# A change to a kernel

A Trainium2 kernel in raw Bass. Each change is traced through the code before it is run; then its result is given, and at the end why.

## The inputs

From the reference program:

~~~python
D_MODEL = 2048
BATCH = 1
SEQ = 256
DEPTH = 1
GDN_HEAD_DIM = 128
GDN_HEADS = D_MODEL // GDN_HEAD_DIM
GDN_WIDTH = GDN_HEADS * GDN_HEAD_DIM
CONV_K = 4
CHUNK = 64
SWA_HEAD_DIM = 64
SWA_Q_HEADS = D_MODEL // SWA_HEAD_DIM
SWA_KV_HEADS = SWA_Q_HEADS // 8
SWA_Q_WIDTH = SWA_Q_HEADS * SWA_HEAD_DIM
SWA_KV_WIDTH = SWA_KV_HEADS * SWA_HEAD_DIM
WINDOW = 128
N_BRANCH = 2
D_FF = 4 * D_MODEL
PROJ_SIZES = (3 * GDN_WIDTH, GDN_WIDTH, GDN_HEADS, GDN_HEADS, SWA_Q_WIDTH, SWA_KV_WIDTH, SWA_KV_WIDTH, N_BRANCH * D_MODEL)
D_IN = 3 * GDN_WIDTH + GDN_WIDTH + 2 * GDN_HEADS + SWA_Q_WIDTH + 2 * SWA_KV_WIDTH + N_BRANCH * D_MODEL
NORM_EPS = 1e-6
kernel_name = "hybrid_gdn_swa_gated_parallel_trunk"
_drawn_inputs = setup_inputs
def setup_inputs(seed: int = 0) -> dict:
    key = jax.random.key(seed)
    ks = jax.random.split(key, 16)
    f32 = jnp.float32
    nrm = lambda k, shape, scale: jax.random.normal(k, shape, f32) * scale
    dt = jnp.exp(jax.random.uniform(ks[5], (DEPTH, GDN_HEADS), f32, np.log(1e-3), np.log(1e-1)))
    return {
        "x": jax.random.normal(ks[0], (BATCH, SEQ, D_MODEL), f32),
        "norm1_g": 1.0 + nrm(ks[1], (DEPTH, D_MODEL), 0.02),
        "w_in": nrm(ks[2], (DEPTH, D_MODEL, D_IN), D_MODEL ** -0.5),
        "conv_w": nrm(ks[3], (DEPTH, CONV_K, 3 * GDN_WIDTH), CONV_K ** -0.5),
        "a_log": jnp.log(jax.random.uniform(ks[4], (DEPTH, GDN_HEADS), f32, 1.0, 16.0)),
        "dt_bias": dt + jnp.log(-jnp.expm1(-dt)),
        "gdn_norm_g": 1.0 + nrm(ks[6], (DEPTH, GDN_HEAD_DIM), 0.02),
        "attn_sinks": nrm(ks[7], (DEPTH, SWA_Q_HEADS), 0.5),
        "w_branch_gdn": nrm(ks[8], (DEPTH, GDN_WIDTH, D_MODEL), GDN_WIDTH ** -0.5),
        "w_branch_swa": nrm(ks[9], (DEPTH, SWA_Q_WIDTH, D_MODEL), SWA_Q_WIDTH ** -0.5),
        "w_out": nrm(ks[10], (DEPTH, D_MODEL, D_MODEL), D_MODEL ** -0.5),
        "norm2_g": 1.0 + nrm(ks[11], (DEPTH, D_MODEL), 0.02),
        "w_ff_up": nrm(ks[12], (DEPTH, D_MODEL, D_FF), D_MODEL ** -0.5),
        "w_ff_down": nrm(ks[13], (DEPTH, D_FF, D_MODEL), D_FF ** -0.5),
        "final_norm_g": 1.0 + nrm(ks[14], (D_MODEL,), 0.02),
    }
def setup_inputs(seed=0):
    import zlib
    import numpy as np
    out = dict(_drawn_inputs(seed))
    spreads = {}
    factors = {'norm1_g': 4.347,
     'gdn_norm_g': 8.0,
     'attn_sinks': 142.203,
     'norm2_g': 12.745,
     'final_norm_g': 21.416}
    for name, (base, spread) in spreads.items():
        noise = np.random.default_rng([zlib.crc32(name.encode()), seed]).standard_normal(out[name].shape)
        drawn = base * np.exp(spread * noise) if base else spread * noise
        out[name] = jnp.asarray(drawn.astype(out[name].dtype))
    for name, factor in factors.items():
        out[name] = (out[name] * factor).astype(out[name].dtype)
    return out
~~~

## The kernel

This version passes the check below. Parts that the changes do not touch are left out, as marked.

~~~python
from contextlib import ExitStack
import concourse.bass as bass
from concourse import mybir
import numpy as np
ALU = mybir.AluOpType
ACT = mybir.ActivationFunctionType
F32 = mybir.dt.float32
F32R = mybir.dt.float32r
U32 = mybir.dt.uint32
AX_X = mybir.AxisListType.X
P = 128
T = 256
NT = T // P
D = 2048
KT = D // P
DFF = 4 * D
NB = 512
HG = 4
NG = 4
C = 64
NCH = T // C
U = NT * HG
HQ = 8
CK = 2
CPO = KT // CK
RING = 4
AHEAD = 3
EPS = 1e-6
NEG = -3.0e38
LEVELS = 5
OUT_SWA = 4 * NG
OUT_MIX1 = OUT_SWA + 5
OUT_MIX2 = OUT_MIX1 + 8
OUT_WO = OUT_MIX2 + 8
OUT_FF = OUT_WO + 4
# ... lines 36 to 65 left out
SP_K, SP_Q, SP_V, SP_O, SP_DIST = (0, 3), (5, 7), (14, 16), (36, 38), 4
STEPS, HALVES = 64, 128
PAIRS, QUADS = HQ // 2, HQ // 4
SWA_MIXED, SWA_TURN = (2, 18), (13, 29)
Q = 32
UP_T, UP_HI, UP_LO = range(0, 8), 10, 13
# ... lines 72 to 77 stand in the diff
            return where.enter_context(nc.sbuf_tensor(name, shape, dt))
        def sem(name):
            return ctx.enter_context(nc.semaphore(name))
        masks = sb("masks_sb", [P, 4 * P + 16 * C])
# ... lines 82 to 86 left out
        raw = sb("raw", [P, RING, CK * NB])
        w_hi = sb("w_hi", [P, RING, CK * NB], F32R)
        w_lo = sb("w_lo", [P, RING, CK * NB], F32R)
# ... lines 90 to 93 left out
        vs = sb("vs", [P, NT, 4 * C])
        with ExitStack() as first:
            wba = sb("wba", [P, 2 * NB], F32R, first)
        with ExitStack() as mixers:
            og_hi = sb("og_hi", [P, KT, T], F32R, mixers)
            og_lo = sb("og_lo", [P, KT, T], F32R, mixers)
            with ExitStack() as gdn:
# ... lines 101 to 107 left out
                mats = sb("mats", [P, 7, U, C], where=gdn)
                solve = sb("solve", [P, U, 2, C], where=gdn)
                S = sb("S", [P, HG, P], where=gdn)
                scall = sb("scall", [P, 9 * 32], where=gdn)
                scg = sb("scg", [P, 9 * U], where=gdn)
                cwg = sb("cwg", [P, 3, HG, 4], where=gdn)
                rg = sb("rg", [P, 5, 8], where=gdn)
            with ExitStack() as swa:
                os_hi = sb("os_hi", [P, KT, T], F32R, swa)
                os_lo = sb("os_lo", [P, KT, T], F32R, swa)
                gb = sb("gb", [P, NT, NB], where=swa)
                qTs = sb("qTs", [P, 4, T], where=swa)
# ... lines 120 to 126 stand in the diff
                esink = sb("esink", [P, HQ, 2], where=swa)
        with ExitStack() as mlp:
            act_hi = sb("act_hi", [P, 32, T], F32R, mlp)
            act_lo = sb("act_lo", [P, 32, T], F32R, mlp)
            rbuf = sb("rbuf", [P, 2, NT, NB], where=mlp)
            nat = sb("nat", [P, NT, D], where=mlp)
            fgain = sb("fgain_sb", [P, D], where=mlp)
        acc = ctx.enter_context(nc.psum_tensor("acc", [P, 2, NT, NB], F32))
        J = ctx.enter_context(nc.psum_tensor("J", [P, 4, NB], F32))
        ident, tri, chunk_ones, ones = (masks[:, i * P:(i + 1) * P] for i in range(4))
        (tri64, eye64, upi, up, nlow1, nup1, *levels) = (
            masks[:, 4 * P + i * C:4 * P + (i + 1) * C] for i in range(16))
        up_level, low_level = levels[:LEVELS], levels[LEVELS:]
        fronts = [a[:, 12:16].rearrange("p a t -> p (a t)").bitcast(F32) for a in (og_hi, og_lo)]
        bounce = [nc.dram_tensor(f"bounce{i}", (P, NT * NB), F32, kind="Internal").ap() for i in range(2)]
# ... lines 142 to 147 stand in the diff
        conv_w = colp[:, 0:192].rearrange("p (k n c) -> p k n c", k=3, c=4)
        gain_cols = (colp[:, 192:192 + KT], None, colp[:, 192 + KT:192 + 2 * KT])
        gdn_gain = colp[:, 224:225]
        chunk_sel = colp[:, 225:227]
# ... lines 152 to 229 left out
        ident_in, colp_in = sem("ident_in"), sem("colp_in")
        first_in = [sem(f"first_in{c}") for c in range(2)]
        first_hi, first_lo, first_turn = (sem(n) for n in ("first_hi", "first_lo", "first_turn"))
        params_in, x_in, x_back, raw_in = sem("params_in"), [sem(f"x_in{i}") for i in range(5)], [sem(f"x_back{i}") for i in range(4)], [sem(f"raw_in{i}") for i in range(RING)]
        hi_ready, lo_ready, chunk_used = sem("hi_ready"), sem("lo_ready"), sem("chunk_used")
        ssq_x, sum_link, sum_ready, half_ready, r_x = (
            sem(n) for n in ("ssq_x", "sum_link", "sum_ready", "half_ready", "r_x"))
        turn_T, turn_hi, turn_lo = sem("turn_T"), sem("turn_hi"), sem("turn_lo")
        wba_ready, ba_done, baT_ready, ba_T, ba_link, ba_act = (
            sem(n) for n in ("wba_ready", "ba_done", "baT_ready", "ba_T", "ba_link", "ba_act"))
        g_ready, decay_done, sc_ready = sem("g_ready"), sem("decay_done"), sem("sc_ready")
        rawg_done, cw_ready, par_ready = sem("rawg_done"), sem("cw_ready"), sem("par_ready")
        front_out, front_in, front_T = sem("front_out"), sem("front_in"), sem("front_T")
        k_T32, k_out, k_in, q_T32, q_out, q_in = (sem(n) for n in ("k_T32", "k_out", "k_in", "q_T32", "q_out", "q_in"))
        v_T32, v_out, v_in, o_T32, o_out, o_in = (sem(n) for n in ("v_T32", "v_out", "v_in", "o_T32", "o_out", "o_in"))
        conv_0, conv_tap, tanh_done, silu_done = (
            sem(n) for n in ("conv_0", "conv_tap", "tanh_done", "silu_done"))
        vb_done, nsq_done, nssq_done, nr_link, nr_done, norm_done = (
            sem(n) for n in ("vb_done", "nsq_done", "nssq_done", "nr_link", "nr_done", "norm_done"))
        inv_link, beta_done, beta_rows = sem("inv_link"), sem("beta_done"), sem("beta_rows")
        nq_done = sem("nq_done")
        rows_rhs, rows_done, arg_done, exp_done, mask_done = (
            sem(n) for n in ("rows_rhs", "rows_done", "arg_done", "exp_done", "mask_done"))
        kk_done, kqp_done, kqm_done, at_ready, x0_link, xu_link, u0_ready, bt_ready, vpass, w_ready, zpass, inv_done, solve_set = (
            sem(n) for n in ("kk_done", "kqp_done", "kqm_done", "at_ready", "x0_link", "xu_link", "u0_ready", "bt_ready", "vpass", "w_ready", "zpass", "inv_done", "solve_set"))
        qt_done, qt_copied = sem("qt_done"), sem("qt_copied")
        s_ready, p1_done, rh_done, p2_done, vo_done, vq_done, o_done, p3_done = (
            sem(n) for n in ("s_ready", "p1_done", "rh_done", "p2_done", "vo_done", "vq_done", "o_done", "p3_done"))
        osq_done, ossq_done, or_done, on_done, og_hi_done, og_lo_done = (
            sem(n) for n in ("osq_done", "ossq_done", "or_done", "on_done", "og_hi_done", "og_lo_done"))
        kv_a, kv_d, kv_T, kT_done, sq_a, sq_d = (sem(n) for n in ("kv_a", "kv_d", "kv_T", "kT_done", "sq_a", "sq_d"))
# ... lines 261 to 266 stand in the diff
        relu_done, relu_sq, up_T, act_hi_done, act_lo_done = (
            sem(n) for n in ("relu_done", "relu_sq", "up_T", "act_hi_done", "act_lo_done"))
        x_added, y_dve, y_act, y_out = sem("x_added"), sem("y_dve"), sem("y_act"), sem("y_out")
        half_used, half_added, nat_ready, nat_link = (sem(n) for n in ("half_used", "half_added", "nat_ready", "nat_link"))
        block = ctx.enter_context(nc.Block())
        @block.sync
        def _(sp):
            def x_part(n):
                cols = X_COLS[n]
                sp.dma_start(xres[:, :, cols], x[:, :, cols]).then_inc(x_in[n], 16)
            for c in range(2):
                x_part(c)
                sp.dma_start(raw[:, c, 0:NB], weights[c][:, 0:NB]).then_inc(first_in[c], 16)
                sp.dma_start(raw[:, c, NB:], weights[c][:, NB:]).then_inc(raw_in[c], 16)
            for c in range(2, RING):
                x_part(c)
                sp.dma_start(raw[:, c], weights[c]).then_inc(raw_in[c], 16)
            x_part(RING)
            def front_write(k):
                w, n = divmod(k, 3)
                sp.wait_ge(rawg_done, 4 * w + n + 1)
                if k > 1:
                    sp.wait_ge(front_T, k - 1)
                sp.dma_start(bounce[k % 2], slot(n)).then_inc(front_out, 16)
            def front_read(k):
                sp.wait_ge(front_out, 16 * (k + 1))
                if k:
                    sp.wait_ge(front_T, k)
                if k > 2 and k % 3 == ITEM_Q:
                    sp.wait_ge(vb_done, k // 3)
# ... lines 297 to 301 left out
            def quarters(dst, kept, done):
                for to in range(P // Q):
                    sp.dma_start(dst[to * Q:(to + 1) * Q].rearrange("i (r f) -> i r f", r=P // Q),
                                 kept.rearrange("(r i) (p f) -> i p r f", i=Q, p=P // Q)[:, to]).then_inc(done, 16)
            def turn_back(c, g):
                if c == SP_K[0]:
                    sp.wait_ge(k_T32, g + 1)
                    sp.dma_start(k_bounce, slot(ITEM_K)).then_inc(k_out, 16)
                if c == SP_K[1]:
                    sp.wait_ge(k_out, 16 * (g + 1))
                    quarters(k_rows, k_bounce, k_in)
                if c == SP_Q[0]:
                    sp.wait_ge(q_T32, g + 1)
                    sp.dma_start(q_bounce, slot(ITEM_Q)).then_inc(q_out, 16)
                if c == SP_Q[1]:
                    sp.wait_ge(q_out, 16 * (g + 1))
                    if g:
                        sp.wait_ge(nsq_done, 2 * g)
                    quarters(q_rows, q_bounce, q_in)
                if c == SP_V[0]:
                    sp.wait_ge(v_T32, g + 1)
                    sp.dma_start(v_bounce, slot(ITEM_V)).then_inc(v_out, 16)
                if c == SP_V[1]:
                    sp.wait_ge(v_out, 16 * (g + 1))
                    quarters(v_rows, v_bounce, v_in)
                if c == SP_O[0]:
                    sp.wait_ge(o_T32, g + 1)
                    sp.dma_start(o_bounce, o_turning).then_inc(o_out, 16)
                if c == SP_O[1]:
                    sp.wait_ge(o_out, 16 * (g + 1))
                    if g < NG - 1:
                        sp.wait_ge(silu_done, 4 * g + 6)
                    quarters(o_rows(g), o_bounce, o_in)
            def groups(a, b):
                for c in range(a, b):
                    for g in range(NG):
                        turn_back(c - 4 * CPO * (g + 1), g)
                    for n in range(3):
                        for w in range(NG):
                            if c == 4 * CPO * w + SP_OUT[n]:
                                front_write(3 * w + n)
                            if c == 4 * CPO * w + SP_BACK[n]:
                                front_read(3 * w + n)
                    sp.wait_ge(lo_ready, c - RING + 1)
                    sp.dma_start(raw[:, c % RING], weights[c]).then_inc(raw_in[c % RING], 16)
            def stream(a, b):
                with sp.Fori(a, b) as q:
                    for i in range(RING):
                        sp.wait_ge(lo_ready, RING * q + (i - RING + 1))
                        sp.dma_start(raw[:, i], weights[bass.ds(RING * q + i, 1)].rearrange(
                            "a p n -> p (a n)")).then_inc(raw_in[i], 16)
            first_swa = OUT_MIX1 * CPO // RING
# ... lines 354 to 360 stand in the diff
                for n, w in enumerate(Y_DVE):
                    sp.wait_ge(y_dve, len(Y_DVE) * t + n + 1)
                    sp.dma_start(out[:, t, w], nat[:, t, w]).then_inc(y_out, 16)
            sp.wait_ge(y_out, 16 * (len(Y_DVE) + len(Y_ACT)) * NT)
        @block.tensor
        def _(pe):
            mm, tr = nc.tensor.matmul, nc.tensor.transpose
            def product(par, t, aT_hi, aT_lo, c, k, first, last):
                kt = c * CK + k
                w, tok, o = slice(k * NB, (k + 1) * NB), slice(t * P, (t + 1) * P), acc[:, par, t]
                mm(o, aT_hi[:, kt, tok], w_hi[:, c % RING, w], start=first, stop=False)
                mm(o, aT_hi[:, kt, tok], w_lo[:, c % RING, w], start=False, stop=False)
                return mm(o, aT_lo[:, kt, tok], w_hi[:, c % RING, w], start=False, stop=last)
            def by_halves(c0, par, aT_hi, aT_lo, nch):
                for t in range(NT):
                    for c in range(nch - RING, nch):
                        if t == 0:
                            pe.wait_ge(lo_ready, c0 + (c + 1))
# ... lines 379 to 381 left out
            def opening():
# ... lines 383 to 394 left out
                for c in range(2):
# ... lines 396 to 409 left out
                    pe.wait_ge(lo_ready, c + 1)
# ... lines 411 to 413 left out
            def output(c0, par, aT_hi, aT_lo, free, jobs=None, nch=CPO, h0=0, before=None, end=None, fine=None, begin=0):
                for c in range(begin, nch if end is None else end):
                    if before:
                        before(c)
                    pe.wait_ge(lo_ready, c0 + (c + 1))
# ... lines 419 to 467 left out
            def gdn_step(s, g):
                if s == PE_ROWS:
# ... lines 470 to 472 left out
                    mm(J[:, 2], chunk_ones, mat(M_B0), start=True, stop=True).then_inc(rows_done, 1)
# ... lines 474 to 496 left out
                for c in range(NCH):
# ... lines 498 to 521 left out
                    if s == PE_P3[c]:
# ... lines 523 to 525 left out
                        for m in range(2):
                            for par in range(2):
                                r = rows(par)
                                ins = mm(s_new(2 * m + par), kn3[r, 2 * c + m], VO[r, m * P:(m + 1) * P], start=True, stop=True)
                        ins.then_inc(p3_done, 1)
            def turn_q(j):
                pe.wait_ge(sq_a, j + 1)
                pe.wait_ge(sq_d, j + 1)
                for m in range(HG):
                    for t in range(NT):
                        ins = tr(J[:, m, (2 + t) * P:(3 + t) * P],
                                 xres[:, t, j * NB + m * P:j * NB + (m + 1) * P], ident)
# ... lines 538 to 551 stand in the diff
                for a in range(2):
                    for pb in range(2):
                        r = slice(pb * C, pb * C + C)
                        mm(J[:, 2 * a + pb, 0:P], qTs[r, 2 * q + a, 0:P], kT[r, j, 0:P], start=True, stop=True)
                        ins = mm(J[:, 2 * a + pb, P:3 * P], qTs[r, 2 * q + a, P:T], kT[r, j], start=True, stop=True)
                ins.then_inc(score_done, 1)
            def turn_probs():
                for a in range(2):
                    for t in range(NT):
                        for pb in range(2):
                            ins = tr(J[:, 2 * t + a, pb * P:(pb + 1) * P], prob[:, 2 * a + pb, t * P:(t + 1) * P], ident)
                ins.then_inc(p_T, 1)
            def swa_step(h, j):
                if j == 0 and h == 0:
                    turn_q(0)
                for q in range(QUADS):
                    n = QUADS * j + q
# ... lines 569 to 583 stand in the diff
                    pe.wait_ge(wba_ready, 2)
                    for kt in range(KT):
                        w = slice(kt * 64, (kt + 1) * 64)
                        o = J[0:64, 1, 0:T]
                        mm(o, wba[:, w], hT_hi[:, kt, :], start=(kt == 0), stop=False)
                        ins = mm(o, wba[:, w], hT_lo[:, kt, :], start=False, stop=(kt == KT - 1))
                    ins.then_inc(ba_done, 1)
                if h == 21:
                    pe.wait_ge(baT_ready, 1)
                    for t in range(NT):
                        for i in range(2):
                            ins = mm(J[:, 0, t * 32:(t + 1) * 32], baT[:, t * P:(t + 1) * P], eye64[0:64, i * 32:(i + 1) * 32],
# ... lines 596 to 642 left out
            for n in range(5):
                output((OUT_SWA + n) * CPO, n % 2, hT_hi, hT_lo, free5[n], kv_step, h0=16 * n,
# ... lines 645 to 650 left out
            def mix1(j):
                c0 = j * (2 * CPO) + OUT_MIX1 * CPO
                output(c0, 1, hT_hi, hT_lo, [(gate_done, j)], lambda h: swa_step(h, j), h0=0)
                output(c0 + CPO, 0, og_hi, og_lo, [(sq_a, 4), (sq_d, 4), (merged, j)], lambda h: swa_step(h, j), h0=16)
            for j in range(4):
# ... lines 656 to 662 stand in the diff
                       None if j else last_values)
                output(c0 + CPO, 0, os_hi, os_lo, [(merged, j + 4), (os_lo_done, 4 * QUADS)])
            for i in range(4):
                free = [(gate_done, 8)] if i == 0 else [(merged, 8)] if i == 1 else [(x_added, i - 1)]
                output((OUT_WO + i) * CPO, 1 - i % 2, og_hi, og_lo, free,
# ... lines 668 to 691 left out
        def _(act):
            A = nc.scalar.activation
            def split(q, k):
# ... lines 695 to 697 left out
                act.wait_ge(raw_in[slot], 16 * (q + (dq + 1)))
                if not isinstance(q, int) or RING * q + k > RING - 1:
                    act.wait_ge(chunk_used, RING * q + (k - RING + 1))
                A(w_hi[:, slot], raw[:, slot], ACT.Copy).then_inc(hi_ready, 1)
# ... lines 702 to 745 left out
            def norm_squares(g):
                act.wait_ge(k_in, 16 * (P // Q) * (g + 1))
# ... lines 748 to 752 left out
            def q_squares(g):
                act.wait_ge(q_in, 16 * (P // Q) * (g + 1))
# ... lines 755 to 757 left out
            def gdn_step(h, g):
# ... lines 759 to 790 left out
                if h == ACT_VB:
                    act.wait_ge(v_in, 16 * (P // Q) * (g + 1))
# ... lines 793 to 820 left out
                for c in range(NCH):
                    if h == ACT_VO[c]:
                        act.wait_ge(p2_done, NCH * g + (c + 1))
                        A(VO[:, 0:2 * P], J[:, 1, 0:2 * P], ACT.Copy).then_inc(vo_done, 1)
                        if c == 0:
                            A(vU[:, 0:2 * P], J[:, 3, 0:2 * P], ACT.Copy).then_inc(o_done, 1)
                        else:
                            A(VO[:, 2 * P:4 * P], J[:, 3, 0:2 * P], ACT.Copy).then_inc(vq_done, 1)
# ... lines 829 to 835 left out
            def og_step(h, g):
                if g >= 0 and h == OG_AT[g]:
                    act.wait_ge(o_in, 16 * (P // Q) * (g + 1))
                    for b in range(2):
                        for par in range(2):
                            ins = A(og_head(og_hi, g, 2 * b + par), o_turned(g, b, par), ACT.Copy, scale=gdn_gain)
                        ins.then_inc(og_hi_done, 1)
            def take_q(j):
                act.wait_ge(q_T, j + 1)
                A(qTs[:, 0:2].rearrange("p a (t q) -> p a t q", t=NT), spare(0).rearrange("p a (t q) -> p a t q", t=NT),
# ... lines 846 to 854 stand in the diff
                    take_q(0)
                for i in range(PAIRS):
                    n, a = divmod(PAIRS * j + i, 2)
# ... lines 858 to 864 stand in the diff
                            A(prob[:, w, P:2 * P], sbuf_s[:, w, P:2 * P], ACT.Exp, bias=negm[:, s, 1:2],
                              accum_out=lsum[:, s, 1:2])
                            ins = A(esink[:, s], negm[:, s], ACT.Exp, bias=sinks[:, j * HQ + s:j * HQ + s + 1])
# ... lines 868 to 882 stand in the diff
            act.wait_ge(half_ready, 1)
            A(part[:, 0, 0:1], stat[:, 4:5], ACT.Copy)
            def first_split(c, k, landed, done):
                w = slice(k * NB, (k + 1) * NB)
                act.wait_ge(landed, 16)
                A(w_hi[:, c, w], raw[:, c, w], ACT.Copy).then_inc(done, 1)
# ... lines 889 to 891 left out
            first_split(0, 1, raw_in[0], hi_ready)
            first_split(1, 0, first_in[1], first_hi)
            first_split(1, 1, raw_in[1], hi_ready)
# ... lines 895 to 899 left out
            def decay_step(h):
# ... lines 901 to 907 left out
                if h == 17:
                    act.wait_ge(params_in, 64)
                    A(wba_hi, w_ba_sb, ACT.Copy).then_inc(wba_ready, 1)
# ... lines 911 to 929 left out
            def read(q_end, ops):
                def f():
                    act.wait_ge(chunk_used, RING * q_end)
                    ops()
                return f
            def window(q0, jobs):
                for n in range(4):
                    def ops(n=n):
                        if q0 == 0 and n == 0:
                            act.wait_ge(r_x, 3)
                        if q0:
                            act.wait_ge((k_out, q_out, v_out, silu_done)[n], (4 if n == ITEM_Z else 16) * (q0 // CPO))
# ... lines 942 to 954 left out
                    output(q0 + n * (CPO // RING), jobs, read(q0 + (n + 1) * (CPO // RING), ops), h0=16 * n,
                           turned=0 if q0 == 0 and n == 0 else None)
# ... lines 957 to 977 left out
            for n in range(5):
                def ops(n=n):
                    if n == 0:
# ... lines 981 to 984 left out
                        A(vs[:, 0], acc[:, 0, 0, T:2 * T], ACT.Copy, scale=row_scale(0, 0)).then_inc(kv_a, 1)
# ... lines 986 to 999 left out
            def mix1(j):
                q = j * 4 + OUT_MIX1 * 2
                output(q, lambda h: swa_step(h, j), read(q + 2, gate(1, j)), h0=0)
                output(q + 2, lambda h: swa_step(h, j), lambda: None, h0=16)
            for j in range(4):
# ... lines 1005 to 1011 stand in the diff
                output(q + 2, None, lambda: None)
            def add_squares(n, first, dst):
                def job(h):
                    if h == 4 and n:
# ... lines 1016 to 1030 left out
            def up_job(p, kt, cnt):
                def job(h):
                    if h == UP_HI:
                        act.wait_ge(up_T, cnt)
                        A(act_hi[:, bass.ds(kt, 4), :], turned_up(p).rearrange("p (a t) -> p a t", a=4), ACT.Copy).then_inc(act_hi_done, 1)
# ... lines 1036 to 1053 left out
            for t in range(NT):
# ... lines 1055 to 1060 left out
                for i, w in enumerate(Y_ACT):
                    if i:
                        act.wait_ge(nat_link, 2 * t + 1)
                    A(nat[:, t, w], nat[:, t, w], ACT.Copy, scale=row_scale(2, t)).then_inc(y_act, 1)
# ... lines 1065 to 1067 left out
        def _(dve):
            V = nc.vector
            tt, ts, stt = V.tensor_tensor, V.tensor_scalar, V.scalar_tensor_tensor
            def split(q, k):
# ... lines 1072 to 1074 left out
                dve.wait_ge(hi_ready, RING * q + (k + 1))
                tt(w_lo[:, slot], raw[:, slot], w_hi[:, slot].bitcast(F32), ALU.subtract).then_inc(lo_ready, 1)
# ... lines 1077 to 1085 left out
            def turn(k, i):
                hi, lo = (og_hi, og_lo) if k == 1 else (hT_hi, hT_lo)
# ... lines 1088 to 1123 left out
            def take_front(n, g):
                k = 3 * g + n
                dve.wait_ge(front_in, 16 * 8 * (k + 1))
                V.transpose(front(n).rearrange("p m (b j) -> p b m j", j=Q),
                            fronts[n % 2].rearrange("p (b m i) -> p b m i", m=HG, i=Q)).then_inc(front_T, 1)
            def back_turn(a, n, done):
                V.transpose(slot(n).rearrange("p (r u i) -> p r u i", r=P // Q, u=U),
                            a.rearrange("p (u r j) -> p r u j", r=P // Q, u=U)).then_inc(done, 1)
            def gdn_step(h, g):
                if h == DVE_CW:
                    V.tensor_copy(cwg[:], conv_w[:, :, bass.ds(g * HG, HG), :]).then_inc(cw_ready, 1)
# ... lines 1135 to 1170 left out
                if h == DVE_ROWS:
                    dve.wait_ge(rows_done, g + 1)
                    tt(mat(M_V), J[:, 2].rearrange("p (u c) -> p u c", u=U), wide(scu(DCOL), C), ALU.subtract).then_inc(x0_link, 1)
# ... lines 1174 to 1176 left out
                if h == DVE_NK:
# ... lines 1178 to 1180 left out
                    V.reciprocal(rg[:, 4], rg[:, 0]).then_inc(inv_link, 1)
# ... lines 1182 to 1220 left out
                for c in range(NCH):
# ... lines 1222 to 1237 left out
                    if h == DVE_S[c]:
                        dve.wait_ge(p3_done, 3 * g + (c + 1))
                        if c == 0:
                            V.tensor_copy(S[:, 0::2], J[:, 2, 0:2 * P].rearrange("p (m e) -> p m e", m=2))
                            V.tensor_copy(S[:, 1::2], J[:, 1, 2 * P:4 * P].rearrange("p (m e) -> p m e", m=2)).then_inc(s_ready, 1)
# ... lines 1243 to 1258 left out
                if h == DVE_OT:
                    dve.wait_ge(on_done, g + 1)
                    V.transpose(o_turning.rearrange("p (q u j) -> p q u j", q=P // Q, u=U),
                                vU.rearrange("p (u q i) -> p q u i", q=P // Q, u=U)).then_inc(o_T32, 1)
            def og_step(h, g):
                if g >= 0 and h == OG_AT[g]:
                    for b in range(2):
                        dve.wait_ge(og_hi_done, 2 * g + (b + 1))
                        for par in range(2):
                            hi, lo = (og_head(o, g, 2 * b + par) for o in (og_hi, og_lo))
                            for a in range(2):
                                ins = stt(out=lo[:, :, a], in0=o_turned(g, b, par)[:, :, a], scalar=gdn_gain,
                                          in1=hi[:, :, a].bitcast(F32), op0=ALU.mult, op1=ALU.subtract)
                        ins.then_inc(og_lo_done, 1)
            def take_q(j):
                dve.wait_ge(q_T, j + 1)
# ... lines 1275 to 1285 stand in the diff
                for i in range(PAIRS):
                    pair, a = slice(2 * i, 2 * i + 2), i % 2
                    two = slice(2 * a, 2 * a + 2)
                    if h == BIAS[i]:
                        dve.wait_ge(score_done, QUADS * j + i // 2 + 1)
                        if i == 0:
                            dve.wait_ge(dist_in, 16)
                        if PAIRS * j + i > 1:
                            dve.wait_ge(exps_done, PAIRS * j + i - 1)
                        for pb in range(2):
                            ins = stt(out=sbuf_s[:, 2 * a + pb], in0=dist[:, 0:3 * P],
                                      scalar=slopes[:, j * HQ + 2 * i + pb:j * HQ + 2 * i + pb + 1],
                                      in1=J[:, 2 * a + pb, 0:3 * P], op0=ALU.mult, op1=ALU.add)
                        ins.then_inc(bias_done, 1)
                        dve.wait_ge(bias_done, PAIRS * j + (i + 1))
                        tt(sbuf_s[:, two, P:2 * P], sbuf_s[:, two, P:2 * P], sbuf_s[:, two, 2 * P:3 * P], ALU.max).then_inc(pick_link, 1)
                        dve.wait_ge(pick_link, PAIRS * j + (i + 1))
                        V.tensor_reduce(rmax[:, pair], sbuf_s[:, two, 0:2 * P].rearrange("p s (a k) -> p s a k", a=2), AX_X,
                                        ALU.max).then_inc(max_link, 1)
                        dve.wait_ge(max_link, PAIRS * j + (i + 1))
# ... lines 1306 to 1308 left out
                for i in range(PAIRS):
                    pair, a = slice(2 * i, 2 * i + 2), i % 2
                    if h == PNORM[i]:
                        dve.wait_ge(exps_done, PAIRS * j + (i + 1))
                        tt(lsum[:, pair], lsum[:, pair], esink[:, pair], ALU.add).then_inc(l_link, 1)
                        dve.wait_ge(l_link, j * HQ + (2 * i + 1))
                        V.reciprocal(lsum[:, pair], lsum[:, pair]).then_inc(l_link, 1)
                        dve.wait_ge(l_link, j * HQ + (2 * i + 2))
                        for pb in range(2):
                            for t, keys in ((0, slice(0, P)), (1, slice(P, 2 * P))):
                                ins = ts(prob[:, 2 * a + pb, keys], prob[:, 2 * a + pb, keys], lsum[:, 2 * i + pb, t:t + 1], None,
                                         ALU.mult)
# ... lines 1321 to 1339 stand in the diff
                dve.wait_ge(sum_link, k + 1)
                ts(stat[:, 0:2], stat[:, 0:2], 1.0 / D, EPS, ALU.mult, ALU.add).then_inc(sum_ready, 1)
            def turn_last(k, then=None):
                def job(h):
# ... lines 1344 to 1348 left out
            def quarter(dst, src, n):
                to, at = divmod(n, P // Q)
                return V.transpose(
# ... lines 1352 to 1366 left out
            def first_split(c, k, ready, done):
                w = slice(k * NB, (k + 1) * NB)
                dve.wait_ge(ready, c + 1)
                tt(w_lo[:, c, w], raw[:, c, w], w_hi[:, c, w].bitcast(F32), ALU.subtract).then_inc(done, 1)
            def first_block(c, k, done):
                kt = c * CK + k
                dve.wait_ge(turn_hi, c + 1)
                stt(out=hT_lo[:, kt, :], in0=J[:, c, k * T:(k + 1) * T], scalar=gain_cols[0][:, kt:kt + 1],
                    in1=hT_hi[:, kt, :].bitcast(F32), op0=ALU.mult, op1=ALU.subtract).then_inc(done, 1)
# ... lines 1376 to 1388 left out
            def decay_step(h):
                if h == 15:
                    row_sums(0)
                if h == 17:
                    dve.wait_ge(wba_ready, 1)
                    tt(wba_lo, w_ba_sb, wba_hi.bitcast(F32), ALU.subtract).then_inc(wba_ready, 1)
                if h == 20:
                    dve.wait_ge(ba_done, 1)
                    V.tensor_copy(baT, J[0:64, 1, 0:T]).then_inc(baT_ready, 1)
# ... lines 1398 to 1417 left out
                if h == 32:
                    dve.wait_ge(ba_act, 5)
                    dve.wait_ge(ba_link, 5)
                    tt(flat(K_DEC), J[:, 1, 32:64], flat(DCOL), ALU.subtract).then_inc(ba_link, 1)
                    V.memset(S[:, 0:2], 0.0).then_inc(og_lo_done, 2)
                    V.memset(S[:, 2:4], 0.0).then_inc(o_done, NCH)
# ... lines 1424 to 1438 left out
            def read(q_end, ops):
                def f():
                    dve.wait_ge(chunk_used, RING * q_end)
# ... lines 1442 to 1462 left out
            for n in range(5):
                def ops(n=n):
                    if n == 0:
# ... lines 1466 to 1469 left out
                        ts(vs[:, 1], acc[:, 0, 1, T:2 * T], row_scale(0, 1), None, ALU.mult).then_inc(kv_d, 1)
# ... lines 1471 to 1474 left out
                output(q, last_step, read(q + CPO // RING, ops), h0=16 * n)
            for j in range(4):
                q = j * 4 + OUT_MIX1 * 2
# ... lines 1478 to 1481 left out
                        ins = stt(out=xres[:, t, bass.ds(j * NB, NB)], in0=gb[:, t], scalar=1.0, in1=acc[:, 0, t],
                                  op0=ALU.add, op1=ALU.mult)
                    ins.then_inc(merged, 1)
                output(q, lambda h, j=j: swa_step(h, j), lambda: None, h0=0)
# ... lines 1486 to 1492 stand in the diff
                    dve.wait_ge(gate_done, j + 5)
                    for t in range(NT):
                        ins = stt(out=gb[:, t], in0=gb[:, t], scalar=1.0, in1=acc[:, 0, t], op0=ALU.add, op1=ALU.mult)
                    ins.then_inc(merge_link, 1)
# ... lines 1497 to 1524 left out
            def up_job(p, kt, cnt):
                def job(h):
# ... lines 1527 to 1533 left out
                    if h == UP_LO:
                        dve.wait_ge(act_hi_done, cnt)
                        tt(act_lo[:, bass.ds(kt, 4), :], turned_up(p).rearrange("p (a t) -> p a t", a=4), act_hi[:, bass.ds(kt, 4), :].bitcast(F32),
                           ALU.subtract).then_inc(act_lo_done, 1)
# ... lines 1538 to 1556 left out
            V.tensor_reduce(stat[:, 0:2], part[:, :, 0:3], AX_X, ALU.add).then_inc(sum_link, 1)
# ... lines 1558 to 1577 left out
        def _(pool):
# ... lines 1579 to 1583 left out
            pool.wait_ge(lo_ready, 4)
# ... lines 1585 to 1593 left out
            def group(g):
# ... lines 1595 to 1598 left out
                tt(mat(M_B0), wide(scu(G), C), over(tri64, U), ALU.mult).then_inc(rows_rhs, 1)
# ... lines 1600 to 1604 left out
                tt(mat(M_B0), wide(scu(BETA), C), over(eye64, U), ALU.mult).then_inc(rows_rhs, 1)
                pool.wait_ge(mask_done, 5 * g + 3)
                tt(mat(M_U), mat(M_B1), over(nup1, U), ALU.mult).then_inc(mask_done, 1)
                tt(mat(M_V), mat(M_V), wide(scu(BETA), C), ALU.mult).then_inc(mask_done, 1)
# ... lines 1609 to 1620 left out
            for b in range(4):
                pool.wait_ge(turn_T, CPO + 2 * b + 2)
# ... lines 1623 to 1651 left out
def distances():
    q, k = np.arange(P)[:, None], np.arange(P)[None, :]
    own = np.where(q >= k, k - q, NEG)
    prev = np.where(k > q, k - q - P, NEG)
    return np.concatenate([own, prev, own, q <= k], axis=1).astype(np.float32)
def kernel(**inputs):
# ... lines 1658 to 1667 left out
    stream = []
# ... lines 1669 to 1710 left out
~~~

## The check

Each version is built for the chip and then run in the instruction-level simulator with its race detector on. The run must end, and the outputs must be finite and agree with the reference within bounds. A version can fail by a data race, a semaphore race, a deadlock, NaN or inf, wrong values, a read of memory that it has not written, or a refusal by the build. The simulator fills memory that was never written with NaN and refuses most reads of bytes that still belong to an earlier tile. The race detector takes semaphore waits and drains, with what follows from them, as order. Queue order serves between TensorE's matmuls and transposes, except in the row-tile case below; on another engine it does not order a compute instruction's write after an earlier compute instruction's read, whatever the distance. It also counts as data races, when nothing orders them, two engines on one PSUM bank and 32-partition quadrant, reads included; two matmuls from different row tiles of one tiling mode into one bank and quadrant; and two Pool instructions in which different Q7 cores both read or both write the same 16 partitions, the cores being counted from each operand's start partition. A wait on an engine's compute instruction covers its earlier compute instructions. Most reads of SBUF or PSUM bytes last written under another tensor's name are refused, padding included.

## Change 1, to the kernel above

~~~diff
--- before.py
+++ after.py
@@ -72,6 +72,8 @@
 PAIR_T, PAIR_HI, PAIR_LO = range(0, 8), (10, 12), (12, 14)
 BIAS, EXPS, PNORM = (2, 5, 18, 21), (4, 7, 20, 23), (8, 11, 24, 27)
 OS_HI, OS_LO = (8, 24), (9, 25)
+CUT, LAST_QUAD = (26, 10), 4 * (HQ // 4) - 1
+SP_PROB = (14, 17)
 def hybrid_trunk(nc, x, weights, w_ba, colp_d, rowp_d, masks_d, dist_d, fgain_d, out):
     with ExitStack() as ctx:
         def sb(name, shape, dt=F32, where=ctx):
@@ -120,7 +122,9 @@
                 dist = sb("dist_sb", [P, 4 * P], where=swa)
                 sbuf_s = sb("sbuf_s", [P, 4, 3 * P], where=swa)
                 prob = sb("prob", [P, 4, 2 * P], where=swa)
-                probT = sb("probT", [P, 4, 3 * P], where=swa)
+                probT = sb("probT", [P, 4, 2 * P], where=swa)
+                prob32 = sb("prob32", [P, 8 * P], where=swa)
+                keyed = sb("keyed", [P, 8 * P], where=swa)
                 rmax = sb("rmax", [P, HQ, 2], where=swa)
                 negm = sb("negm", [P, HQ, 2], where=swa)
                 lsum = sb("lsum", [P, HQ, 2], where=swa)
@@ -142,6 +146,9 @@
         q_acc, q_tanh = (xres[:, t, KT * C:].rearrange("p (h t) -> p h t", h=HG) for t in range(NT))
         k_bounce, q_bounce, v_bounce, o_bounce = (
             nc.dram_tensor(f"{i}_bounce", (P, U * P), F32, kind="Internal").ap() for i in "kqvo")
+        p_bounce = nc.dram_tensor("p_bounce", (P, 8 * P), F32, kind="Internal").ap()
+        keyed_q = keyed[:].rearrange("k (r w t i) -> k w t r i", r=P // Q, w=4, t=NT)
+        last_cut = prob32[:].rearrange("k (w n) -> k w n", w=4)
         k_rows, q_rows = (xres[:, t, 0:U * P] for t in range(NT))
         k_tanh, v_rows = k_rows.rearrange("p (h t) -> p h t", h=HG), fronts[1]
         o_turning = vb[:].rearrange("p t n -> p (t n)")
@@ -261,6 +268,7 @@
         dist_in, q_T, qT_a, qT_d = (sem(n) for n in ("dist_in", "q_T", "qT_a", "qT_d"))
         score_done, bias_done, pick_link, max_link, negm_done, exps_done = (
             sem(n) for n in ("score_done", "bias_done", "pick_link", "max_link", "negm_done", "exps_done"))
+        p_T32, p_out, p_in = sem("p_T32"), sem("p_out"), sem("p_in")
         p_T, pT_copied, own_cut, prev_cut, pv_done, l_link, prob_done = (sem(n) for n in ("p_T", "pT_copied", "own_cut", "prev_cut", "pv_done", "l_link", "prob_done"))
         os_hi_done, os_lo_done = sem("os_hi_done"), sem("os_lo_done")
         gate_done, merged, merge_link = sem("gate_done"), sem("merged"), sem("merge_link")
@@ -354,7 +362,22 @@
             groups(RING, RING * first_swa + SP_DIST)
             sp.wait_ge(og_lo_done, 2 * NG + 2)
             sp.dma_start(dist[:], dist_d).then_inc(dist_in, 16)
-            stream(first_swa + SP_DIST // RING, OUT_FF * CPO // RING)
+            def turn_probs(c):
+                for n in range(LAST_QUAD):
+                    if c == CPO * n + SP_PROB[0]:
+                        sp.wait_ge(p_T32, n + 1)
+                        sp.dma_start(p_bounce, prob32[:]).then_inc(p_out, 16)
+                    if c == CPO * n + SP_PROB[1]:
+                        sp.wait_ge(p_out, 16 * (n + 1))
+                        if n:
+                            sp.wait_ge(pv_done, n)
+                        quarters(keyed, p_bounce, p_in)
+            first_mixed, last_mixed = OUT_MIX1 * CPO, OUT_MIX2 * CPO + 2 * RING
+            for c in range(RING * first_swa + SP_DIST, last_mixed):
+                turn_probs(c - first_mixed)
+                sp.wait_ge(lo_ready, c - RING + 1)
+                sp.dma_start(raw[:, c % RING], weights[c]).then_inc(raw_in[c % RING], 16)
+            stream(last_mixed // RING, OUT_FF * CPO // RING)
             sp.dma_start(fgain[:], fgain_d).then_inc(dist_in, 16)
             stream(OUT_FF * CPO // RING, N_CHUNKS // RING)
             for t in range(NT):
@@ -538,14 +561,26 @@
                 ins.then_inc(q_T, 1)
             def values(n):
                 j = n // QUADS
-                pe.wait_ge(pT_copied, n + 1)
+                if n < LAST_QUAD:
+                    pe.wait_ge(p_in, 16 * (P // Q) * (n + 1))
+                else:
+                    pe.wait_ge(pT_copied, 1)
                 pe.wait_ge(prev_cut, n + 1)
+                pe.wait_ge(os_lo_done, min(n, LAST_QUAD - 1))
+                at = 3 * P if n < LAST_QUAD else 2 * P
                 for a in range(2):
                     for t in range(NT):
                         for s in range(t + 1):
                             for pb in range(2):
-                                ins = mm(J[pb * C:(pb + 1) * C, 2 * a + t, 3 * P:4 * P], vs[:, s, j * C:(j + 1) * C],
-                                         probT[:, 2 * a + pb, (t + s) * P:(t + s + 1) * P], start=(s == 0), stop=(s == t))
+                                w = 2 * a + pb
+                                o = J[pb * C:(pb + 1) * C, 2 * a + t, at:at + P]
+                                if n == LAST_QUAD:
+                                    turned = last_cut[:, w, s * P:(s + 1) * P] if t else prob[:, w, 0:P]
+                                elif t:
+                                    turned = probT[:, w, s * P:(s + 1) * P]
+                                else:
+                                    o, turned = o.rearrange("d (r i) -> d r i", i=Q), keyed_q[:, w, 0]
+                                ins = mm(o, vs[:, s, j * C:(j + 1) * C], turned, start=(s == 0), stop=(s == t))
                 ins.then_inc(pv_done, 1)
             def scores(n):
                 j, q = divmod(n, QUADS)
@@ -569,15 +604,20 @@
                     if h == SWA_MIXED[q]:
                         pe.wait_ge(qT_a, j + 1)
                         pe.wait_ge(qT_d, j + 1)
+                        if n > 1:
+                            values(n - 2)
                         if n:
-                            values(n - 1)
+                            pe.wait_ge(bias_done, 2 * n)
                         scores(n)
                     if h == SWA_TURN[q]:
-                        pe.wait_ge(prob_done, 2 * n + 2)
-                        pe.wait_ge(os_lo_done, n)
-                        if q == QUADS - 1 and j < 3:
+                        if n == LAST_QUAD:
+                            pe.wait_ge(prob_done, 2 * n + 2)
+                            pe.wait_ge(os_lo_done, n - 1)
+                            turn_probs()
+                        elif q == QUADS - 1:
+                            pe.wait_ge(bias_done, 2 * n + 2)
+                            pe.wait_ge(os_lo_done, n - 1)
                             turn_q(j + 1)
-                        turn_probs()
             def decay_step(h):
                 if h == 19:
                     pe.wait_ge(params_in, 64)
@@ -656,7 +696,8 @@
                 mix1(j)
             def last_values(h):
                 if h == SWA_MIXED[0]:
-                    values(4 * QUADS - 1)
+                    values(LAST_QUAD - 1)
+                    values(LAST_QUAD)
             for j in range(4):
                 c0 = j * (2 * CPO) + OUT_MIX2 * CPO
                 output(c0, 1, hT_hi, hT_lo, [(gate_done, j + 4)],
@@ -846,9 +887,12 @@
                   ACT.Copy).then_inc(qT_a, 1)
             def take_values(n):
                 act.wait_ge(pv_done, n + 1)
-                act.wait_ge(bias_done, min(2 * n + 4, 4 * PAIRS))
+                act.wait_ge(bias_done, min(2 * n + 6, 4 * PAIRS))
+                if n == LAST_QUAD - 1:
+                    act.wait_ge(pv_done, n + 2)
+                at = 3 * P if n < LAST_QUAD else 2 * P
                 for a in range(2):
-                    ins = A(os_hi[:, 2 * n + a].rearrange("p (t q) -> p t q", t=NT), J[:, 2 * a:2 * a + 2, 3 * P:4 * P], ACT.Copy)
+                    ins = A(os_hi[:, 2 * n + a].rearrange("p (t q) -> p t q", t=NT), J[:, 2 * a:2 * a + 2, at:at + P], ACT.Copy)
                 ins.then_inc(os_hi_done, 1)
             def swa_step(h, j):
                 if j == 0 and h == 0:
@@ -858,7 +902,7 @@
                     if h == EXPS[i]:
                         act.wait_ge(negm_done, PAIRS * j + (i + 1))
                         if n:
-                            act.wait_ge(p_T, n)
+                            act.wait_ge(p_T32, n)
                         for pb in range(2):
                             s, w = 2 * i + pb, 2 * a + pb
                             A(prob[:, w, 0:P], sbuf_s[:, w, 0:P], ACT.Exp, bias=negm[:, s, 0:1], accum_out=lsum[:, s, 0:1])
@@ -868,15 +912,14 @@
                         ins.then_inc(exps_done, 1)
                 for q in range(QUADS):
                     n = QUADS * j + q
-                    if h == OS_HI[q] and n:
-                        take_values(n - 1)
+                    if h == OS_HI[q] and n > 1:
+                        take_values(n - 2)
                     if h == SWA_TURN[q]:
-                        act.wait_ge(p_T, n + 1)
-                        if n:
-                            act.wait_ge(pv_done, n)
-                        A(probT[:, :, 0:P].rearrange("p (a b) q -> p a b q", a=2),
-                          J[:, 0:2, 0:2 * P].rearrange("p a (b q) -> p a b q", b=2), ACT.Copy).then_inc(pT_copied, 1)
-                        if q == QUADS - 1 and j < 3:
+                        if n == LAST_QUAD:
+                            act.wait_ge(p_T, 1)
+                            A(prob[:, :, 0:P].rearrange("p (a b) q -> p a b q", a=2),
+                              J[:, 0:2, 0:2 * P].rearrange("p a (b q) -> p a b q", b=2), ACT.Copy).then_inc(pT_copied, 1)
+                        elif q == QUADS - 1:
                             take_q(j + 1)
             act.dma_start(masks[:, 0:P], masks_d[:, 0:P]).then_inc(ident_in, 16)
             act.dma_start(colp[:, 192:], colp_d[:, 192:]).then_inc(colp_in, 16)
@@ -1005,7 +1048,8 @@
                 mix1(j)
             def last_values(h):
                 if h == OS_HI[0]:
-                    take_values(4 * QUADS - 1)
+                    take_values(LAST_QUAD - 1)
+                    take_values(LAST_QUAD)
             for j in range(4):
                 q = j * 4 + OUT_MIX2 * 2
                 output(q, turn_pair(1, j - 1) if j else last_values, read(q + 2, gate(1, j + 4)))
@@ -1275,11 +1319,23 @@
                 V.tensor_copy(qTs[:, 2:4].rearrange("p a (t q) -> p a t q", t=NT),
                               spare(1).rearrange("p a (t q) -> p a t q", t=NT)).then_inc(qT_d, 1)
             def take_values(n):
-                dve.wait_ge(os_hi_done, n + 1)
+                dve.wait_ge(os_hi_done, n + 1 if n < LAST_QUAD - 1 else LAST_QUAD + 1)
                 for a in range(2):
                     hi, lo = (o[:, 2 * n + a].rearrange("p (t q) -> p t q", t=NT) for o in (os_hi, os_lo))
-                    ins = tt(lo, J[:, 2 * a:2 * a + 2, 3 * P:4 * P], hi.bitcast(F32), ALU.subtract)
+                    at = 3 * P if n < LAST_QUAD else 2 * P
+                    ins = tt(lo, J[:, 2 * a:2 * a + 2, at:at + P], hi.bitcast(F32), ALU.subtract)
                 ins.then_inc(os_lo_done, 1)
+            def cut_step(n):
+                if 0 <= n < LAST_QUAD:
+                    dve.wait_ge(p_in, 16 * (P // Q) * (n + 1))
+                    if n:
+                        dve.wait_ge(pv_done, n)
+                    turned = keyed_q[:, :, 1]
+                    prev, cut = (probT[:, :, i * P:(i + 1) * P].rearrange("p w (r i) -> p w r i", i=Q) for i in range(2))
+                    own = dist[:, 3 * P:4 * P].rearrange("p (r i) -> p r i", i=Q).unsqueeze(1).broadcast_to([P, 4, P // Q, Q])
+                    tt(cut, turned, own, ALU.mult).then_inc(own_cut, 1)
+                    dve.wait_ge(own_cut, n + 1)
+                    tt(prev, turned, cut, ALU.subtract).then_inc(prev_cut, 1)
             def swa_step(h, j):
                 if j == 0 and h == 0:
                     take_q(0)
@@ -1321,19 +1377,28 @@
                         ins.then_inc(prob_done, 1)
                 for q in range(QUADS):
                     n = QUADS * j + q
-                    if h == OS_LO[q] and n:
-                        take_values(n - 1)
+                    if h == OS_LO[q] and n > 1:
+                        take_values(n - 2)
                     if h == SWA_TURN[q]:
-                        dve.wait_ge(p_T, n + 1)
-                        dve.wait_ge(pv_done, n)
-                        turned = J[:, 2:4, 0:2 * P].rearrange("p a (b q) -> p a b q", b=2)
-                        cut = probT[:].rearrange("p (a b) q -> p a b q", a=2)
-                        own = dist[:, 3 * P:4 * P].unsqueeze(1).unsqueeze(1).broadcast_to([P, 2, 2, P])
-                        tt(cut[:, :, :, 2 * P:3 * P], turned, own, ALU.mult).then_inc(own_cut, 1)
-                        dve.wait_ge(own_cut, n + 1)
-                        tt(cut[:, :, :, P:2 * P], turned, cut[:, :, :, 2 * P:3 * P], ALU.subtract).then_inc(prev_cut, 1)
-                        if q == QUADS - 1 and j < 3:
-                            take_q(j + 1)
+                        if n == LAST_QUAD:
+                            dve.wait_ge(p_T, 1)
+                            dve.wait_ge(p_out, 16 * n)
+                            turned = J[:, 2:4, 0:2 * P].rearrange("p a (b q) -> p a b q", b=2)
+                            cut = last_cut.rearrange("p (a b) q -> p a b q", a=2)
+                            own = dist[:, 3 * P:4 * P].unsqueeze(1).unsqueeze(1).broadcast_to([P, 2, 2, P])
+                            tt(cut[:, :, :, P:2 * P], turned, own, ALU.mult).then_inc(own_cut, 1)
+                            dve.wait_ge(own_cut, n + 1)
+                            tt(cut[:, :, :, 0:P], turned, cut[:, :, :, P:2 * P], ALU.subtract).then_inc(prev_cut, 1)
+                        else:
+                            dve.wait_ge(prob_done, 2 * n + 2)
+                            if n:
+                                dve.wait_ge(p_out, 16 * n)
+                            V.transpose(prob32[:].rearrange("p (r u i) -> p r u i", r=P // Q, u=8),
+                                        prob[:].rearrange("p w n -> p (w n)").rearrange("p (u r j) -> p r u j", r=P // Q, u=8)).then_inc(p_T32, 1)
+                            if q == QUADS - 1:
+                                take_q(j + 1)
+                    if h == CUT[q]:
+                        cut_step(n if q == 0 else n - 2)
             def row_sums(k):
                 dve.wait_ge(ssq_x, 4 * k + 8)
                 V.tensor_reduce(stat[:, 0:2], part[:, :, 0:4], AX_X, ALU.add).then_inc(sum_link, 1)
@@ -1486,7 +1551,8 @@
                 output(q + 2, lambda h, j=j: swa_step(h, j), read(q + 4, merge), h0=16)
             def last_values(h):
                 if h == OS_LO[0]:
-                    take_values(4 * QUADS - 1)
+                    take_values(LAST_QUAD - 1)
+                    take_values(LAST_QUAD)
             for j in range(4):
                 q = j * 4 + OUT_MIX2 * 2
                 def merge(j=j):
~~~

### Trace

1. The hunks, in order.
- Constants: `CUT = (26, 10)`, `LAST_QUAD` = 7, `SP_PROB = (14, 17)`.
- SBUF: probT shrinks from 4×3P to 4×2P; prob32 and keyed are new, 4 KiB per partition each.
- DRAM: p_bounce; beside it the views keyed_q of keyed and last_cut of prob32, both in SBUF.
- Semaphores: p_T32, p_out, p_in.
- SP: turn_probs(c) joins an unrolled chunk loop, and `stream` starts later.
- PE: values(n) gets new waits and sources, runs two quads late, and quad 7 lands at column 2P; SWA_MIXED, SWA_TURN and last_values change.
- ACT: take_values, the EXPS wait, the SWA_TURN copy into prob for quad 7 only, and last_values.
- DVE: take_values, cut_step, the SWA_TURN transpose, last_values.

2. Is the permutation right? Each 32×32 transpose gives prob32[32b+x, r, u, y] = prob[32b+y, u, 32r+x], with u = 2w+t. `quarters` sets keyed[32·to+i, r, f] = p_bounce[32r+i, to, f], which is prob[query 32r+y, u, key 32·to+i]. keyed_q's `(r w t i)` matches that with key on the partition. The four quarters fill all 128 rows and 1024 columns, so keyed has no unwritten byte.

3. Cut and product. The fourth block of dist is `q <= k`, read as key ≤ query, so `cut` is the own part at columns P:2P and `prev` is at 0:P. `probT[:, w, s * P:...]` pairs s=0 with prev and s=1 with own, matching vs[:, s]. For t=0 the moving operand is k×4×32 and the output is viewed the same way. cut_step has three free dimensions, as the removed operands had. These values are correct.

4. Chunk loop. first_swa·RING = first_mixed, so the loop starts at relative chunk 4 and ends at 72. The transfers for n=0 come at chunks 14 and 17, for n=3 at 38 and 41, and for n=6 at 62 and 65, all inside. last_mixed is a multiple of 4, so stream resumes at the next slot.

5. p_T32 for n comes at global h=16n+13, chunk 8n+6, before the load of chunk 8n+14. The quarters wait pv_done n, from values(n-1) at h=16n+18, chunk 8n+9. cut_step(n) runs at h=16n+26, chunk 8n+13, and needs SP only past load 8n+16, whose wait is lo_ready for chunk 8n+12. No cycle appears in the printed lines.

6. Bounce reuse. DMA n writes p_bounce after p_T32 n+1. DVE ran cut_step(n-1) at h=16n+10, waiting p_in 64n, before that transpose at 16n+13, so the previous reads are over. The next prob32 write waits `p_out` 16n. Refilling keyed waits pv_done n, and values(n-1) had itself waited prev_cut n, so both readers of keyed are finished. The p_in totals cannot mix batches, for the same reason.

7. prob and probT. EXPS of quad n waits p_T32 n, so the transpose of quad n-1 has read prob; for quad 7 that count is 7, which exists. cut_step(n) waits pv_done n before overwriting probT. The own_cut wait separates its two dependent operations. These close.

8. J in the regular steps. At n=3, values(1) waits prev_cut 2, from cut_step(1) at h=42, after the quad-2 biases at h=34 and 37. So DVE's earlier bank reads are covered although `bias_done` 6 is waited later. scores(3) then waits that 6. take_values(1) on ACT waits bias_done 8, covering scores(3) and its bias reads. turn_q waits bias_done 8 and os_lo_done 2. values(2) waits os_lo_done 2. Each bank handover is ordered.

9. Quad 7, turning. PE waits prob_done 16 and os_lo_done 6, then transposes into columns 0:2P of all four banks and raises p_T. ACT copies banks 0–1 into prob; DVE cuts banks 2–3 into prob32 after p_out 112. DVE ran cut_step(6) at h=26, so own_cut and prev_cut go 7, then 8 at h=29. This part closes.

10. What orders values(6), issued in last_values at h=2, against those quad-7 reads? Its waits are `p_in` 448, `prev_cut` 7 and `os_lo_done` 6. prev_cut 7 comes from cut_step(6) at h=26, before DVE reads J for quad 7 at h=29. pT_copied is waited only inside values(7), which follows. Yet values(6) writes J[.., 2a+t, 3P:4P] in all four banks and every quadrant, while ACT may be reading banks 0–1 and DVE banks 2–3. Disjoint columns do not help: the Trainium skill on PSUM says two engines on one bank and 32-partition quadrant collide whatever the address. The removed code's values(7) waited pT_copied 8 and prev_cut 8 before any such write.

11. Could another PE wait cover it? The mix2 output waits `(gate_done, j + 4)` = 4, raised by mix1(3)'s gate at the end of its first half, before h=29. lo_ready at h=2 of mix2 is for relative chunk 65. With AHEAD = 3 that split belongs to iteration 62, whose steps are h=28 and 29. It covers the h=29 reads only if both ACT and DVE put the split after the iteration's jobs. The output loops of ACT and DVE are left out, so that order is unprinted; no printed wait closes the gap. bias_done and prob_done are too early as well.

12. Remaining tail. ACT's take_values(6) waits pv_done 8, so values(7) is finished before ACT reads. DVE waits os_hi_done 8 for both quads. values(7) reads prob and prob32 after pT_copied 1 and prev_cut 8. os_lo_done ends at 8, as the mix2 output expects.

13. Space. probT gives back 2 KiB and 8 KiB is added. The printed mixer and SWA buffers total 65536+4096+4096+2048+6144+16384 = 98304 bytes plus small ones (some SWA lines may be unseen), against the mlp scope's 98304, which already fits. The full total cannot be formed.

14. Weighing. Values, bounce reuse and liveness hold. The open place is values(6) entering all four J banks with only prev_cut 7 behind it, while ACT's copy and DVE's cut of quad 7 have no printed completion wait before it. A PSUM bank race is the expected failure; the reservation is the hidden order of splits and jobs.

Verdict before the run: it fails with a data race (chance of passing: 40 in 100).

### Result

The version failed with a data race.

~~~text
PsumBankConflict: PSUM bank conflict (core 0): PE WRITE(J) and the earlier Activation READ(J) both use PSUM bank 4, partitions 0-31, and nothing orders them: the earlier instruction is Activation instruction #763 and engine PE is only synchronized with Activation instructions through #762.
Prior Instruction I-11078 : ACT Activation wait:S[p_T]>=1 out=[dt.float32@prob_set:[[1024, 128], [256, 4], [1, 128]]] in=[dt.float32@J_set:[[2048, 128], [512, 2], [1, 256]], 0, 1, 0] func=ActivationFunctionType.Copy  update:S[pT_copied]++1
Current Instruction I-5683 :  PE Matmult wait:S[os_lo_done]>=6 out=[dt.float32@J_set+384:[[2048, 64], [1, 128]]] in=[dt.float32@keyed_set:[[1024, 128], [256, 4], [1, 32]], dt.float32@vs_set+192:[[512, 128], [1, 64]]] start_tensor_calc=True stop_tensor_calc=True tile_size=(128, 64) tile_position=(0, 0) 
~~~

## Trying a fix

Step 10 found it: the matmul at `J_set+384` reading `keyed_set` is `values(6)`, and Activation #763 is quad 7's copy raising `pT_copied`. PE is covered only through #762. `last_values` must wait for that copy, and for `prev_cut` 8 behind DVE's reads.

~~~diff
--- before.py
+++ after.py
@@ -697,4 +697,6 @@
             def last_values(h):
                 if h == SWA_MIXED[0]:
+                    pe.wait_ge(pT_copied, 1)
+                    pe.wait_ge(prev_cut, LAST_QUAD + 1)
                     values(LAST_QUAD - 1)
                     values(LAST_QUAD)
~~~

Both engines finish reading the turned quad 7 before `values(6)` writes any J bank. `pT_copied` reaches 1 and `prev_cut` reaches 8 at h=29, from transposes that PE issued before `last_values`, so the waits can be met. No space is added. Later `take_values` calls wait for both products. The remaining risk is a second fault hidden behind the first, perhaps where the new SBUF layout meets buffers in the left-out lines. Chance of passing: 80 in 100.

The patched version passed the check.

The pass confirms that the two waits together order `values(6)` behind quad 7's reads; the patched version was not run on a chip. It cures the fault. No run tested `prev_cut` 8 alone, so its need rests on the code. In these two calls the waits on `pT_copied` and `prev_cut` inside `values` now repeat met conditions. Given up is any overlap of `values(6)` with quad 7's copy and cut. The hidden second fault that the forecast feared did not show.

## Why change 1 failed

The rule is that two engines on one PSUM bank and 32-partition quadrant need an order whatever columns they touch, as the Trainium skill's PSUM page states. Before the change, `values(7)` had this order from `pT_copied` 8 and `prev_cut` 8, and in the printed lines no PE write to `J` stood between quad 7's turn and those waits. On a chip, accesses that overlapped would raise `PSUM_COLLISION` and give wrong reads.

The trace in hindsight. The forecast was right, and step 10 decided it. Step 11 rested on the left-out output loops: it left open whether `lo_ready` for relative chunk 65 covers the h=29 reads. The message settles that for ACT, since PE's knowledge of ACT stopped one instruction short of the copy. For the DVE reads the doubt stays open, because no run tested them alone; the patched version orders them with `prev_cut` 8.

To carry over. When a change adds one more write into PSUM banks ahead of a later call, check that the last accesses by other engines to those banks and quadrants are ordered before the first of the two calls, because disjoint columns of one bank and quadrant still conflict.
